# A change to a kernel

A Trainium2 kernel in Tile. Each change is traced through the code before it is run; then its result is given, and at the end why.

## The inputs

From the reference program:

~~~python
D_MODEL = 1024
BATCH = 1
SEQ = 256
DEPTH = 1
HEAD_DIM = 64
ROPE_THETA = 10000.0
NORM_EPS = 1e-6
NEG = -1e30
NSA_HEADS = 12
NSA_KV_GROUPS = 3
NSA_HPG = NSA_HEADS // NSA_KV_GROUPS
CMP_BLOCK = 32
CMP_STRIDE = 16
CMP_HIDDEN = 256
SLC_BLOCK = 64
SLC_TOPK = 16
WIN_SIZE = 512
SLC_Q_BLOCK = 64
WIN_Q_BLOCK = 128
DIL_PAIRS = ((128, 1), (512, 4), (2048, 16))
DIL_GROUPS = len(DIL_PAIRS)
DIL_HPG = 4
DIL_HEADS = DIL_GROUPS * DIL_HPG
DIL_NKEYS = max(w // d + 1 for w, d in DIL_PAIRS)
DIL_Q_BLOCK = 128
D_FF = 4 * D_MODEL
Q_A_COLS = NSA_HEADS * HEAD_DIM
KV_A_COLS = NSA_KV_GROUPS * HEAD_DIM
GATE_A_COLS = 3 * NSA_HEADS
QKV_B_COLS = DIL_HEADS * HEAD_DIM
IN_SIZES = (Q_A_COLS, KV_A_COLS, KV_A_COLS, KV_A_COLS, KV_A_COLS, KV_A_COLS, KV_A_COLS,
            GATE_A_COLS, QKV_B_COLS, QKV_B_COLS, QKV_B_COLS, D_MODEL, D_MODEL)
IN_COLS = sum(IN_SIZES)
SPLIT_POINTS = tuple(int(c) for c in np.cumsum(IN_SIZES)[:-1])
_drawn_inputs = setup_inputs
def setup_inputs(seed: int = 0) -> dict:
    key = jax.random.key(seed)
    ks = jax.random.split(key, 21)
    L = DEPTH
    def nrm(k, shape, scale):
        return scale * jax.random.normal(k, shape, jnp.float32)
    def gain(k, n):
        return 1.0 + 0.02 * jax.random.normal(k, (L, n), jnp.float32)
    return {
        "x": jax.random.normal(ks[0], (BATCH, SEQ, D_MODEL), jnp.float32),
        "norm1_g": gain(ks[1], D_MODEL),
        "w_in": nrm(ks[2], (L, D_MODEL, IN_COLS), D_MODEL ** -0.5),
        "q_norm_a": gain(ks[3], HEAD_DIM),
        "k_norm_cmp": gain(ks[4], HEAD_DIM),
        "k_norm_slc": gain(ks[5], HEAD_DIM),
        "k_norm_win": gain(ks[6], HEAD_DIM),
        "cmp_k_pos": nrm(ks[7], (L, CMP_BLOCK, HEAD_DIM), 0.2),
        "cmp_k_w1": nrm(ks[8], (L, CMP_BLOCK * HEAD_DIM, CMP_HIDDEN), (CMP_BLOCK * HEAD_DIM) ** -0.5),
        "cmp_k_w2": nrm(ks[9], (L, CMP_HIDDEN, HEAD_DIM), CMP_HIDDEN ** -0.5),
        "cmp_v_pos": nrm(ks[10], (L, CMP_BLOCK, HEAD_DIM), 0.2),
        "cmp_v_w1": nrm(ks[11], (L, CMP_BLOCK * HEAD_DIM, CMP_HIDDEN), (CMP_BLOCK * HEAD_DIM) ** -0.5),
        "cmp_v_w2": nrm(ks[12], (L, CMP_HIDDEN, HEAD_DIM), CMP_HIDDEN ** -0.5),
        "q_norm_b": gain(ks[13], HEAD_DIM),
        "k_norm_b": gain(ks[14], HEAD_DIM),
        "w_o_a": nrm(ks[15], (L, Q_A_COLS, D_MODEL), Q_A_COLS ** -0.5),
        "w_o_b": nrm(ks[16], (L, DIL_HPG * HEAD_DIM, D_MODEL), (DIL_HPG * HEAD_DIM) ** -0.5),
        "w_out": nrm(ks[17], (L, D_MODEL, D_MODEL), D_MODEL ** -0.5),
        "norm2_g": gain(ks[18], D_MODEL),
        "w_up": nrm(ks[19], (L, D_MODEL, D_FF), D_MODEL ** -0.5),
        "w_down": nrm(ks[20], (L, D_FF, D_MODEL), D_FF ** -0.5),
    }
def setup_inputs(seed=0):
    import zlib
    import numpy as np
    out = dict(_drawn_inputs(seed))
    spreads = {}
    factors = {'norm1_g': 8.0,
     'q_norm_a': 8.0,
     'k_norm_cmp': 21.825,
     'k_norm_slc': 8.0,
     'k_norm_win': 8.0,
     'cmp_k_pos': 4.916,
     'q_norm_b': 8.0,
     'k_norm_b': 8.0,
     'norm2_g': 9.471,
     'cmp_v_pos': 6.636}
    for name, (base, spread) in spreads.items():
        noise = np.random.default_rng([zlib.crc32(name.encode()), seed]).standard_normal(out[name].shape)
        drawn = base * np.exp(spread * noise) if base else spread * noise
        out[name] = __import__('jax').numpy.asarray(drawn.astype(out[name].dtype))
    for name, factor in factors.items():
        out[name] = (out[name] * factor).astype(out[name].dtype)
    return out
~~~

## The kernel

This version passes the check below.

~~~python
from contextlib import ExitStack
import concourse.bass as bass
import concourse.tile as tile
from concourse import mybir
from concourse._compat import with_exitstack
F32 = mybir.dt.float32
F32R = mybir.dt.float32r
BF16 = mybir.dt.bfloat16
AF = mybir.ActivationFunctionType
OP = mybir.AluOpType
AX = mybir.AxisListType
PSUM = bass.MemoryType.PSUM
S = 256
D_MODEL = 1024
DH = 64
EPS = 1e-6
NT = 2
NCMP = 15
CHUNKS = [("kv_c", 384), ("kv_s", 384), ("kv_w", 420), ("q_a0", 384), ("q_a1", 384),
          ("q_b0", 384), ("k_b0", 384), ("v_b0", 384), ("q_b1", 384), ("k_b1", 384), ("v_b1", 384)]
GATE_UNITS = 10
OB_AHEAD = 2
POOL_LO_END = 90
MASK_COLS = 272 + 144 + 384 + 768
D = {"qk": 1.4, "sm": 4, "pv": 1.6, "dqk": 1, "dsm": 2, "rope": 10, "turn": 0.8, "kvc": 1.5, "most": 3,
     "pool_lo": 5, "wbufs": 5, "ahead": 4, "extra": 18, "rbufs": 4, "copy": 3, "man": 0, "gpool": 0, "vpool": 1, "spool": 0, "phib": 3,
     "warm": 8, "cz": 4, "ch": 1, "ck": 4, "kneed": None}
PIECE = 840
def f(ap):
    return ap.bitcast(F32)
class Order:
    def __init__(self):
        self.clock = 0.0
        self.tasks = []
        self.events = set()
    def pe(self, us):
        self.clock += us
    def add(self, gen, delay=0.0):
        self.tasks.append([gen, self.clock + delay, None])
    def ready(self, t):
        if t[2] is not None:
            if t[2] not in self.events:
                return False
            t[2] = None
        return t[1] <= self.clock
    def step(self, t):
        r = next(t[0], self)
        if r is self:
            self.tasks.remove(t)
        elif isinstance(r, str):
            t[2] = r
        else:
            t[1] = self.clock + r
    def run_ready(self, most):
        for _ in range(most):
            t = next((t for t in self.tasks if self.ready(t)), None)
            if t is None:
                return
            self.step(t)
    def force(self):
        live = [t for t in self.tasks if t[2] is None or t[2] in self.events]
        assert live, [t[2] for t in self.tasks]
        t = min(live, key=lambda t: t[1])
        self.clock = max(self.clock, t[1])
        t[2] = None
        self.step(t)
    def pump(self, filler, most=2):
        for r in filler:
            if isinstance(r, str):
                while r not in self.events:
                    self.force()
            self.run_ready(most)
    def drain(self):
        while self.tasks:
            self.force()
@with_exitstack
def hybrid_layer(ctx: ExitStack, tc: tile.TileContext, A, out, dbg=None):
    nc = tc.nc
    const = ctx.enter_context(tc.tile_pool(name="const", bufs=1))
    raw_p = ctx.enter_context(tc.tile_pool(name="raw", bufs=D["rbufs"]))
    w_p = ctx.enter_context(tc.tile_pool(name="w", bufs=D["wbufs"]))
    big = ctx.enter_context(tc.tile_pool(name="big", bufs=1))
    tok = ctx.enter_context(tc.tile_pool(name="tok", bufs=2))
    att = ctx.enter_context(tc.tile_pool(name="att", bufs=2))
    ps = ctx.enter_context(tc.tile_pool(name="ps", bufs=2, space=PSUM))
    if D.get("man",1): ctx.enter_context(tc.manual_schedule(engines={mybir.EngineType.PE}))
    od = Order()
    pe = od.pe
    def t8(shape, dt, name):
        return big.tile(shape, dt, name=name, tag="t8", bufs=5)
    def n6(shape, dt, name):
        return big.tile(shape, dt, name=name, tag="n6", bufs=8)
    def bank(name, tag, bufs, dt=F32):
        return ps.tile([128, 512], dt, name=name, tag="bank", bufs=8)
    def acc_bank():
        return bank("acc", "acc", 2)
    def tp_bank(dt=F32):
        return bank("tp", "tp", 2, dt)
    pieces = []
    def halves(src, n):
        return [src[:, c:c + n] for c in range(0, src.shape[1], n)]
    def chunk_plan(c):
        name, n = CHUNKS[c]
        return [p for u in range(2) for p in halves(A[name][u], 2 * n)]
    def cell_plan(a, b):
        return [p for u in range(a, b) for p in halves(A["cells"][u], 768)]
    for c in range(3):
        pieces += chunk_plan(c)
    cw = [A["cw1"][:, c:min(8192, c + 768)] for c in range(0, 8192, 768)]
    for i in range(2):
        for q, p in enumerate(chunk_plan(3 + i)):
            pieces.append(p)
            pieces += [cw[n // 3] for n in range(i * 16 + q * 4, i * 16 + q * 4 + 4) if n % 3 == 0]
    pieces += cell_plan(0, GATE_UNITS)
    for c in range(5, len(CHUNKS)):
        pieces += chunk_plan(c)
    pieces += cell_plan(GATE_UNITS, 64)
    raws, parts = [], []
    taken = [0]
    def load_to(n):
        while len(raws) < min(n, len(pieces)):
            src = pieces[len(raws)]
            raw = raw_p.tile([128, PIECE], F32, name="raw", tag="raw")
            if len(raws) < 4:
                q = len(raws)
                nc.sync.dma_start(xk[:, :, q * 256:(q + 1) * 256], A["xk"][:, :, q * 256:(q + 1) * 256])
            nc.sync.dma_start(raw[:, :src.shape[1]], src)
            raws.append(raw)
    def split_to(n):
        most = min(n, len(pieces))
        while len(parts) < most:
            n = len(parts)
            load_to(n + 1)
            m = pieces[n].shape[1]
            src = raws[n][:, :m]
            if n < D["extra"] and n % 5 == 3:
                hi = att.tile([128, PIECE], F32R, name="wh", tag="P", bufs=4)
                lo = att.tile([128, PIECE], F32R, name="wl", tag="P", bufs=4)
            elif n < D["extra"] and n % 5 == 4:
                w = t8([128, 2, PIECE], F32R, "w2")
                hi, lo = w[:, 0], w[:, 1]
            else:
                hi = w_p.tile([128, PIECE], F32R, name="wh", tag="wh")
                lo = w_p.tile([128, PIECE], F32R, name="wl", tag="wl")
            nc.scalar.copy(hi[:, :m], src)
            p = D["pool_lo"]
            eng = nc.gpsimd if p and 4 <= n < POOL_LO_END and n % p == p - 1 else nc.vector
            eng.tensor_sub(lo[:, :m], src, f(hi[:, :m]))
            parts.append((hi, lo))
    def weights():
        i = taken[0]
        taken[0] += 1
        split_to(i + 1 + min(D["ahead"] + (3 if i < D["extra"] - 4 else 0), 1 + i))
        load_to(len(parts) + D["rbufs"])
        return parts[i]
    left = [0, None]
    def cell():
        if left[0] % 6 == 0:
            left[1] = weights()
        c = left[0] % 6 * 128
        left[0] += 1
        return [w[:, c:c + 128] for w in left[1]]
    ident = const.tile([128, 128], F32, name="ident")
    nc.sync.dma_start(ident, A["ident"])
    g12 = const.tile([128, 16], F32, name="g12")
    nc.sync.dma_start(g12, A["g12"])
    xk = t8([128, 2, 1024], F32, "xk")
    load_to(4)
    gr = n6([128, 2, 6, 64], F32, "gr")
    gsrc = A["gr"]
    nc.sync.dma_start(gr.rearrange("p a b c -> p (a b c)"),
                      bass.AP(tensor=gsrc.tensor, offset=gsrc.offset, ap=[[0, 128], [1, 768]]))
    rope = n6([128, NT, 2, 64], F32, "rope")
    nc.sync.dma_start(rope, A["rope"])
    ropec = const.tile([48, 2, 64], F32, name="ropec")
    nc.sync.dma_start(ropec, A["ropec"])
    posT = const.tile([128, 2, 16], F32, name="posT")
    nc.sync.dma_start(posT, A["posT"])
    cw2 = const.tile([128, 2, 2, 64], F32, name="cw2")
    nc.sync.dma_start(cw2, A["cw2"])
    rowm = const.tile([128, 1], F32, name="rowm")
    nc.sync.dma_start(rowm, A["rowm"])
    mask = const.tile([128, MASK_COLS], BF16, name="mask")
    nc.sync.dma_start(mask, A["mask"])
    identb = const.tile([128, 128], BF16, name="identb")
    nc.sync.dma_start(identb, A["identb"])
    nhalf = const.tile([128, 16], F32, name="nhalf")
    nc.gpsimd.memset(nhalf, -0.5)
    ones = const.tile([128, 128], F32, name="ones")
    nc.gpsimd.memset(ones, 1.0)
    warm = acc_bank()
    for i in range(D["warm"]):
        nc.tensor.matmul(warm[:, 0:128], ones, ones, start=True, stop=True)
    hT = [t8([128, 8, S], F32R, f"hT{i}") for i in range(2)]
    def turn_x(k):
        pt = tp_bank()
        for t in range(NT):
            nc.tensor.transpose(pt[:, t * 128:(t + 1) * 128], xk[:, t, k * 128:(k + 1) * 128], ident)
        nc.scalar.activation(hT[0][:, k], pt[:, 0:S], AF.Copy, scale=g12[:, k:k + 1])
        nc.vector.scalar_tensor_tensor(hT[1][:, k], pt[:, 0:S], g12[:, k:k + 1], f(hT[0][:, k]),
                                       op0=OP.mult, op1=OP.subtract)
    rs = const.tile([128, NT], F32, name="rs")
    idr = const.tile([128, 128], F32R, name="idr")
    ropeg = {}
    def setup():
        ss = const.tile([128, NT], F32, name="ss")
        for t in range(NT):
            junk = att.tile([128, 1024], F32, name="junk", tag="P", bufs=4)
            nc.scalar.activation(junk, xk[:, t], AF.Square, scale=1.0 / 32.0, accum_out=ss[:, t:t + 1])
        nc.vector.tensor_scalar(ss, ss, EPS, None, op0=OP.add)
        nc.gpsimd.tensor_tensor(rs, ss, nhalf[:, 0:NT], op=OP.pow)
        nc.vector.tensor_copy(idr, ident)
        for kind in (1, 2, 0, 3, 4):
            tab = const.tile([128, NT, 2, 64], F32, name=f"ropeg{kind}")
            for i in range(2):
                nc.gpsimd.tensor_mul(tab[:, :, i], rope[:, :, i],
                                     gr[:, i, kind][:, None, :].to_broadcast([128, NT, 64]))
            ropeg[kind] = tab
        tab = const.tile([48, 2, 64], F32, name="ropeg5")
        nc.gpsimd.tensor_mul(tab, ropec, gr[0:48, :, 5])
        ropeg[5] = tab
    def proj(n, post, need=None, first=False):
        acc = [acc_bank() for _ in range(NT)]
        for i in range(4):
            if first and i == 0:
                for k in range(2):
                    turn_x(k)
            hi, lo = weights()
            if first and i < 3:
                turn_x(2 * i + 2)
                turn_x(2 * i + 3)
            for t in range(NT):
                o = acc[t][:, :n]
                ts = slice(t * 128, (t + 1) * 128)
                for kk in range(2):
                    k = i * 2 + kk
                    c = slice(kk * n, (kk + 1) * n)
                    nc.tensor.matmul(o, hT[0][:, k, ts], hi[:, c], start=k == 0, stop=False)
                    nc.tensor.matmul(o, hT[0][:, k, ts], lo[:, c], start=False, stop=False)
                    nc.tensor.matmul(o, hT[1][:, k, ts], hi[:, c], start=False, stop=k == 7)
                pe(6 * n / 2400)
                if i == 3:
                    if t == 0 and need:
                        yield need
                    y = tok.tile([128, 420], F32, name="y", tag="y", bufs=3)
                    nc.scalar.activation(y[:, :n], o, AF.Copy, scale=rs[:, t:t + 1])
                    od.add(post(t, y))
                yield 0
    def normrope(y, h, kind, t, sumscale, eps):
        n = h * 64
        sq = tok.tile([128, 384], F32, name="sq", tag="sq", bufs=1)
        nc.scalar.activation(sq[:, :n], y, AF.Square, scale=sumscale)
        st = tok.tile([128, 2, 8], F32, name="st", tag="st", bufs=4)
        nc.vector.tensor_reduce(st[:, 0, :h], sq[:, :n].rearrange("p (h d) -> p h d", d=64), axis=AX.X, op=OP.add)
        nc.vector.tensor_scalar(st[:, 0, :h], st[:, 0, :h], eps, None, op0=OP.add)
        nc.gpsimd.tensor_tensor(st[:, 1, :h], st[:, 0, :h], nhalf[:, :h], op=OP.pow)
        tab = ropeg[kind]
        y4 = y.rearrange("p (h a d) -> p h a d", a=2, d=32)
        t2 = tok.tile([128, 384], F32, name="t2", tag="t2", bufs=1)
        s4 = tab[:, t, 1].rearrange("p (a d) -> p a d", a=2)
        for a in range(2):
            nc.gpsimd.tensor_mul(t2[:, :n].rearrange("p (h a d) -> p h a d", a=2, d=32)[:, :, a],
                                 y4[:, :, 1 - a], s4[:, None, a].to_broadcast([128, h, 32]))
        t1 = tok.tile([128, 384], F32, name="t1", tag="t1")
        nc.vector.tensor_mul(t1[:, :n].rearrange("p (h d) -> p h d", d=64),
                             y.rearrange("p (h d) -> p h d", d=64),
                             tab[:, t, 0][:, None, :].to_broadcast([128, h, 64]))
        nc.vector.tensor_add(t1[:, :n], t1[:, :n], t2[:, :n])
        v = t1[:, :n].rearrange("p (h d) -> p h d", d=64)
        nc.vector.tensor_mul(v, v, st[:, 1, :h][:, :, None].to_broadcast([128, h, 64]))
        return v
    copies = [0]
    def evac_copy(dst, src):
        copies[0] += 1
        if copies[0] % D["copy"]:
            nc.scalar.copy(dst, src)
        else:
            nc.vector.tensor_copy(dst, src)
    def turn(dst, src, m):
        pt = tp_bank(F32R)
        for i in range(m):
            nc.tensor.transpose(pt[:, i * 128:(i + 1) * 128], src[:, i].rearrange("p a d -> p (a d)"), idr)
        evac_copy(dst, f(pt[:, :m * 128]).rearrange("p (h c) -> p h c", c=128))
        pe(m * 0.11)
    def q_out(v, t, qd):
        ql = tok.tile([128, 6, 2, 64], F32R, name="ql", tag="qk", bufs=3)
        nc.scalar.copy(ql[:, :, 0], v)
        nc.vector.tensor_sub(ql[:, :, 1], v, f(ql[:, :, 0]))
        yield D["rope"]
        for a in range(0, 6, 3):
            turn(qd[:, a:a + 3, t * 128:(t + 1) * 128], ql[:, a:a + 3], 3)
            yield D["turn"]
    def k_out(v, h, dst):
        kd = [tok.tile([128, 6, 2, 64], F32R, name=f"kd{i}", tag="qk", bufs=3) for i in range(2)]
        vb = v[:, :, None, :].to_broadcast([128, h, 2, 64])
        nc.scalar.copy(kd[0][:, :h], vb)
        nc.vector.tensor_sub(kd[1][:, :h], vb, f(kd[0][:, :h]))
        yield D["rope"]
        for i in range(2):
            for a in range(0, h, 3):
                turn(dst(i, a), kd[i][:, a:a + 3], 3)
                yield D["turn"]
    def v_out(vt, y3):
        nc.scalar.copy(vt[:, :, 0], y3)
        (nc.gpsimd if D["vpool"] else nc.vector).tensor_sub(vt[:, :, 1], y3, f(vt[:, :, 0]))
    st_ = {}
    vC = const.tile([16, 3, 2, 64], F32R, name="vC")
    gates = const.tile([128, NT, 12, 3], F32, name="gates")
    KCOL = {(1, 0): 128, (1, 1): 0, (2, 0): 256, (2, 1): 400}
    def post_kvc(t, y):
        yield D["kvc"]
        for i in range(2):
            pt = tp_bank()
            for g in range(3):
                c = i * 192 + g * 64
                nc.tensor.transpose(pt[0:64, g * 128:(g + 1) * 128], y[:, c:c + 64], ident)
            pe(0.33)
            v = pt[0:64, 0:384].rearrange("p (g a b) -> p b g a", g=3, b=2)
            kv = st_["kvT"][i]
            nc.scalar.copy(kv[0:64, :, t * 64:(t + 1) * 64], v[:, 0])
            nc.vector.tensor_copy(kv[64:128, :, t * 64:(t + 1) * 64], v[:, 1])
            if t == 1:
                make_blk(i)
                od.events.add(f"blk{i}")
            yield 0.3
    def make_blk(i):
        b32 = att.tile([128, 16, 3, 16], F32, name="b32", tag="P", bufs=4)
        nc.gpsimd.memset(b32[:, :, :, 15], 0.0)
        src = st_["kvT"][i].rearrange("p g (c i) -> p i g c", i=8)
        for ih in range(2):
            nc.gpsimd.tensor_add(b32[:, ih * 8:(ih + 1) * 8, :, 0:15], src[:, :, :, ih:ih + 15],
                                 posT[:, i, ih * 8:(ih + 1) * 8][:, :, None, None].to_broadcast([128, 8, 3, 15]))
        bt = n6([128, 2, 16, 48], F32R, "blk")
        b3 = b32.rearrange("p i g c -> p i (g c)")
        nc.scalar.copy(bt[:, 0], b3)
        nc.vector.tensor_sub(bt[:, 1], b3, f(bt[:, 0]))
        st_[f"blk{i}"] = bt
    def cmp_mlp(i):
        yield f"blk{i}"
        blk = st_[f"blk{i}"]
        acc = bank("hacc", "pv", 1)
        o = acc[0:48, 0:256]
        for ii in range(16):
            n = i * 16 + ii
            if n % 3 == 0:
                st_["cw"] = weights()
            hi, lo = [w[:, n % 3 * 256:(n % 3 + 1) * 256] for w in st_["cw"]]
            nc.tensor.matmul(o, blk[:, 0, ii], hi, start=ii == 0, stop=False)
            nc.tensor.matmul(o, blk[:, 0, ii], lo, start=False, stop=False)
            nc.tensor.matmul(o, blk[:, 1, ii], hi, start=False, stop=ii == 15)
            pe(0.32)
            if ii % 2:
                yield 0
        z = n6([128, 256], F32, "z")[0:48]
        nc.scalar.copy(z, o)
        od.add(cmp_post(i, z))
    def cmp_post(i, z):
        a = tok.tile([48, 256], F32, name="za", tag="t1")
        nc.scalar.activation(a, z, AF.Square)
        nc.vector.tensor_scalar(a, a, 0.044715, 1.0, op0=OP.mult, op1=OP.add)
        nc.vector.tensor_mul(a, a, z)
        nc.scalar.activation(a, a, AF.Tanh, scale=0.7978845608028654)
        nc.vector.scalar_tensor_tensor(z, a, 1.0, z, op0=OP.add, op1=OP.mult)
        yield D["cz"]
        pt = tp_bank()
        for k in range(2):
            nc.tensor.transpose(pt[:, k * 48:(k + 1) * 48], z[:, k * 128:(k + 1) * 128], ident[0:48, 0:48])
        pe(0.2)
        hid = tok.tile([128, 2, 48], F32, name="hid", tag="hid", bufs=2)
        nc.scalar.activation(hid, pt[:, 0:96].rearrange("p (k c) -> p k c", k=2), AF.Copy, scale=0.5)
        yield D["ch"]
        po = tp_bank()
        if i == 0:
            for k in range(2):
                nc.tensor.matmul(po[0:48, 0:64], hid[:, k], cw2[:, 0, k], start=k == 0, stop=k == 1)
            pe(0.25)
            kc = tok.tile([48, 64], F32, name="kc", tag="hid", bufs=2)
            nc.scalar.copy(kc, po[0:48, 0:64])
            t1 = tok.tile([48, 2, 64], F32, name="kc1", tag="t1")
            st = tok.tile([48, 2], F32, name="kcs", tag="kcs", bufs=1)
            nc.scalar.activation(t1[:, 0], kc, AF.Square, scale=0.125, accum_out=st[:, 0:1])
            nc.vector.tensor_scalar(st[:, 0:1], st[:, 0:1], EPS, None, op0=OP.add)
            nc.gpsimd.tensor_tensor(st[:, 1:2], st[:, 0:1], nhalf[0:48, 0:1], op=OP.pow)
            tab = ropeg[5]
            nc.vector.tensor_mul(t1[:, 0], kc, tab[:, 0])
            for h in range(2):
                nc.vector.tensor_mul(t1[:, 1, h * 32:(h + 1) * 32], kc[:, (1 - h) * 32:(2 - h) * 32],
                                     tab[:, 1, h * 32:(h + 1) * 32])
            nc.vector.tensor_add(t1[:, 0], t1[:, 0], t1[:, 1])
            nc.vector.tensor_scalar(t1[:, 0], t1[:, 0], st[:, 1:2], None, op0=OP.mult)
            kd = [tok.tile([48, 2, 64], F32R, name=f"kcd{j}", tag=f"kcd{j}", bufs=1) for j in range(2)]
            vb = t1[:, 0][:, None, :].to_broadcast([48, 2, 64])
            nc.scalar.copy(kd[0], vb)
            nc.vector.tensor_sub(kd[1], vb, f(kd[0]))
            yield D["ck"]
            pt = tp_bank(F32R)
            for j in range(2):
                nc.tensor.transpose(pt[:, j * 48:(j + 1) * 48], kd[j].rearrange("p a d -> p (a d)"), idr[0:48, 0:48])
            pe(0.2)
            for j in range(2):
                nc.scalar.copy(st_["kT"][j][:, :, 384:400],
                               f(pt[:, j * 48:(j + 1) * 48]).rearrange("p (g c) -> p g c", g=3))
        else:
            for g in range(3):
                for k in range(2):
                    nc.tensor.matmul(po[0:16, g * 64:(g + 1) * 64], hid[:, k, g * 16:(g + 1) * 16], cw2[:, 1, k],
                                     start=k == 0, stop=k == 1)
            pe(0.7)
            y3 = po[0:16, 0:192].rearrange("p (g d) -> p g d", g=3)
            nc.scalar.copy(vC[:, :, 0], y3)
            nc.vector.tensor_sub(vC[:, :, 1], y3, f(vC[:, :, 0]))
        od.events.add(f"cmp{i}")
    def post_kv(kind):
        def run(t, y):
            v_out(st_["vSW"][:, kind - 1, t], y[:, 192:384].rearrange("p (g d) -> p g d", g=3))
            if kind == 2:
                gt = gates[:, t].rearrange("p h c -> p (h c)")
                nc.scalar.activation(gt, y[:, 384:420], AF.Exp, scale=-1.0)
                nc.vector.tensor_scalar(gt, gt, 1.0, None, op0=OP.add)
                nc.vector.reciprocal(gt, gt)
                if t == 0:
                    nc.vector.tensor_scalar(gates[:, 0, :, 0], gates[:, 0, :, 0], rowm, None, op0=OP.mult)
            v = normrope(y[:, 0:192], 3, kind, t, 0.125, EPS)
            off = KCOL[kind, t]
            yield from k_out(v, 3, lambda i, a: st_["kT"][i][:, a:a + 3, off:off + 128])
            od.events.add(f"k{kind}{t}")
        return run
    def post_q(kind, qd, name):
        def run(t, y):
            v = normrope(y[:, 0:384], 6, kind, t, 1.0, 64 * EPS)
            yield from q_out(v, t, qd(), )
            od.events.add(f"{name}{t}")
        return run
    def transpose_p(srcs, rows):
        n = len(srcs) * 128
        pt = tp_bank()
        for i, s in enumerate(srcs):
            nc.tensor.transpose(pt[0:rows, i * 128:(i + 1) * 128], s, ident)
        pe(0.11 * len(srcs))
        hi = att.tile([128, 512], F32R, name="phi", tag="phi", bufs=D["phib"])
        lo = att.tile([128, 512], F32R, name="plo", tag="plo", bufs=D["phib"])
        nc.scalar.copy(hi[0:rows, :n], pt[0:rows, :n])
        nc.vector.tensor_sub(lo[0:rows, :n], pt[0:rows, :n], f(hi[0:rows, :n]))
        return hi[0:rows, :n], lo[0:rows, :n]
    def pv(o, v, hi, lo, start, stop):
        nc.tensor.matmul(o, v[:, 0], hi, start=start, stop=False)
        nc.tensor.matmul(o, v[:, 0], lo, start=False, stop=False)
        nc.tensor.matmul(o, v[:, 1], hi, start=False, stop=stop)
        pe(hi.shape[1] * 3 / 2400)
    def store_y(o, npair, ncol, k0, c0):
        ov = o.rearrange("p (a b c) -> p b a c", b=2, c=ncol)
        y = st_["y"][:, k0:k0 + npair, c0:c0 + ncol]
        nc.scalar.copy(y[0:64], ov[:, 0])
        nc.vector.tensor_copy(y[64:128], ov[:, 1])
    def split_y(k0, k1):
        for k in range(k0, k1, 2):
            y = st_["y"][:, k:k + 2]
            nc.scalar.copy(st_["yT"][0][:, k:k + 2], y)
            nc.vector.tensor_sub(st_["yT"][1][:, k:k + 2], y, f(st_["yT"][0][:, k:k + 2]))
    def qk(o, q, ks, masks):
        for j in range(2):
            nc.tensor.matmul(o, q, ks[j], start=j == 0, stop=False)
        for n, (a, b, m) in enumerate(masks):
            nc.tensor.matmul(o[:, a:b], identb, mask[:, m:m + b - a], start=False, stop=n == len(masks) - 1)
        pe(o.shape[1] * 2.5 / 2400)
    def nsa(g, t):
        b = 2 * g + t
        if b >= 1:
            yield f"nsa_qk{b - 1}"
        if b >= 2:
            yield f"nsa{b - 2}"
        for e in (f"k1{t}", f"k2{t}", f"qa{g * 4 // 6}{t}", f"qa{(g * 4 + 3) // 6}{t}", "cmp0"):
            yield e
        PP = [att.tile([128, 2, 528], F32, name="P", tag="P", bufs=4) for _ in range(2)]
        nm = att.tile([128, 4, 3], F32, name="nm", tag="nm", bufs=2)
        den = att.tile([128, 4, 3], F32, name="den", tag="den", bufs=2)
        w = 256 if t else 128
        kT = [p[:, g] for p in st_["kT"]]
        def q(r):
            h = g * 4 + r
            return st_["qa"][h // 6][:, h % 6, t * 128:(t + 1) * 128]
        def expo(r, seg, src, dst):
            nc.scalar.activation(dst, src, AF.Exp, bias=nm[:, r, seg:seg + 1], scale=1.0,
                                 accum_out=den[:, r, seg:seg + 1])
        def negmax(dst, src, axis=AX.X):
            nc.vector.tensor_reduce(dst, src, axis=axis, op=OP.max, negate=True)
        for pair in range(2):
            P = PP[pair]
            r0 = pair * 2
            if t == 0:
                for r in (r0, r0 + 1):
                    sp = bank("sp", "s", 3)
                    qk(sp[:, 0:272], q(r), [k[:, 128:400] for k in kT], [(0, 272, 0)])
                    negmax(nm[:, r, 1:3], sp[:, 0:256].rearrange("p (s k) -> p s k", s=2))
                    negmax(nm[:, r, 0:1], sp[:, 256:272])
                    expo(r, 1, sp[:, 0:128], P[:, r % 2, 0:128])
                    expo(r, 2, sp[:, 128:256], P[:, r % 2, 128:256])
                    expo(r, 0, sp[:, 256:272], P[:, r % 2, 512:528])
                    yield D["qk"]
            else:
                sa = bank("sa", "s", 3)
                for r in (r0, r0 + 1):
                    o = sa[:, r % 2 * 256:(r % 2 + 1) * 256]
                    qk(o, q(r), [k[:, 0:256] for k in kT], [(0, 128, 0)])
                negmax(nm[:, r0:r0 + 2, 1], sa.rearrange("p (h k) -> p h k", h=2))
                for r in (r0, r0 + 1):
                    expo(r, 1, sa[:, r % 2 * 256:(r % 2 + 1) * 256], P[:, r % 2, 0:256])
                yield D["qk"]
                for r in (r0, r0 + 1):
                    sp = bank("sp", "s", 3)
                    qk(sp[:, 0:272], q(r), [k[:, 256:528] for k in kT], [(128, 272, 272)])
                    s2 = sp[:, 0:288].rearrange("p (b k) -> p b k", b=2)[:, :, 0:128]
                    negmax(nm[:, r, 2:3], s2, AX.XY)
                    negmax(nm[:, r, 0:1], sp[:, 128:144])
                    expo(r, 2, s2, P[:, r % 2, 256:512].rearrange("p (b k) -> p b k", b=2))
                    expo(r, 0, sp[:, 128:144], P[:, r % 2, 512:528])
                    yield D["qk"]
            rr = slice(r0, r0 + 2)
            nc.vector.reciprocal(den[:, rr], den[:, rr])
            nc.vector.tensor_mul(den[:, rr], den[:, rr], gates[:, t, g * 4 + r0:g * 4 + r0 + 2])
            if D["spool"]:
                nc.gpsimd.tensor_mul(P[:, :, 0:w], P[:, :, 0:w], den[:, rr, 1:2].to_broadcast([128, 2, w]))
            else:
                for r in (r0, r0 + 1):
                    nc.vector.tensor_scalar(P[:, r % 2, 0:w], P[:, r % 2, 0:w], den[:, r, 1:2], None, op0=OP.mult)
            nc.gpsimd.tensor_mul(P[:, :, w:2 * w], P[:, :, w:2 * w], den[:, rr, 2:3].to_broadcast([128, 2, w]))
            nc.gpsimd.tensor_mul(P[:, :, 512:528], P[:, :, 512:528], den[:, rr, 0:1].to_broadcast([128, 2, 16]))
        od.events.add(f"nsa_qk{b}")
        yield D["sm"]
        yield "cmp1"
        if b:
            yield f"nsa{b - 1}"
        vS, vW = st_["vSW"][:, 0], st_["vSW"][:, 1]
        segs = [(0, vS[:, 0, g], 128), (128, vW[:, 0, g], 128)]
        if t:
            segs = [(0, vS[:, 1, g], 128), (128, vS[:, 0, g], 128), (256, vW[:, 0, g], 128), (384, vW[:, 1, g], 128)]
        segs.append((512, vC[:, g], 16))
        o = None
        prev = None
        for n, (c, v, rows) in enumerate(segs):
            cur = transpose_p([PP[r // 2][:, r % 2, c:c + rows] for r in range(4)], rows)
            if prev:
                if o is None:
                    o = bank("pvo", "pv", 1)[0:64]
                pv(o, prev[1], *prev[0], n == 1, False)
            prev = (cur, v)
            yield D["pv"]
        pv(o, prev[1], *prev[0], False, True)
        store_y(o, 2, 128, 2 * g, t * 128)
        od.events.add(f"nsa{b}")
    def post_dk(half):
        def run(t, y):
            v = normrope(y[:, 0:384], 6, 4, t, 0.125, EPS)
            yield from k_out(v, 6, lambda i, a: st_[f"dk{half}"][i][:, a:a + 3, t * 128:(t + 1) * 128])
            od.events.add(f"dk{half}{t}")
        return run
    def post_dv(half):
        def run(t, y):
            v_out(st_[f"dv{half}"][:, t], y[:, 0:384].rearrange("p (h d) -> p h d", d=64))
            od.events.add(f"dv{half}{t}")
            return
            yield
        return run
    def dil(half):
        for e in [f"{n}{half}{t}" for n in ("dq", "dk", "dv") for t in range(NT)]:
            yield e
        yield "nsa5"
        if half:
            yield "dil0"
        dq, dk, dv = st_[f"dq{half}"], st_[f"dk{half}"], st_[f"dv{half}"]
        po = bank("dpo", "pv", 1)
        PS = []
        for sl in range(2):
            P = [att.tile([128, 1 + t, 384], F32, name=f"P{t}", tag="P", bufs=4) for t in range(2)]
            PS.append(P)
            for t in range(NT):
                n = t + 1
                nm = att.tile([128, 4], F32, name="dnm", tag="dnm", bufs=2)
                den = att.tile([128, 4], F32, name="dden", tag="dden", bufs=2)
                sps = []
                for kt in range(n):
                    sp = bank("dsp", "s", 3)[:, 0:384]
                    sps.append(sp)
                    for g in range(3):
                        h = sl * 3 + g
                        for j in range(2):
                            nc.tensor.matmul(sp[:, g * 128:(g + 1) * 128], dq[:, h, t * 128:(t + 1) * 128],
                                             dk[j][:, h, kt * 128:(kt + 1) * 128], start=j == 0 and g == 0, stop=False)
                    c = 416 + (t + kt) * 384
                    nc.tensor.matmul(sp, identb, mask[:, c:c + 384], start=False, stop=True)
                    pe(0.6)
                    nc.vector.tensor_reduce(nm[:, kt:kt + 1], sp, axis=AX.X, op=OP.max, negate=True)
                if t:
                    nc.vector.tensor_tensor(nm[:, 0:1], nm[:, 0:1], nm[:, 1:2], op=OP.min)
                for kt in range(n):
                    nc.scalar.activation(P[t][:, kt], sps[kt], AF.Exp, bias=nm[:, 0:1], scale=1.0,
                                         accum_out=den[:, kt:kt + 1])
                if t:
                    nc.vector.tensor_add(den[:, 0:1], den[:, 0:1], den[:, 1:2])
                nc.vector.reciprocal(den[:, 2:3], den[:, 0:1])
                nc.vector.tensor_scalar(P[t], P[t], den[:, 2:3], None, op0=OP.mult)
                yield D["dqk"]
        yield D["dsm"]
        prev = None
        for sl in range(2):
            P = PS[sl]
            for g in range(3):
                c = slice(g * 128, (g + 1) * 128)
                cur = transpose_p([P[0][:, 0, c], P[1][:, 0, c], P[1][:, 1, c]], 128)
                if prev:
                    dpv(po, dv, *prev)
                prev = (cur, sl, g)
                yield D["pv"]
        dpv(po, dv, *prev)
        store_y(po[0:64], 1, 256, 6 + half, 0)
        od.events.add(f"dil{half}")
    def dpv(po, dv, p, sl, g):
        hi, lo = p
        h = sl * 3 + g
        o = po[0:64, sl * 256:(sl + 1) * 256]
        pv(o, dv[:, 0, h], hi[:, 0:256], lo[:, 0:256], g == 0, False)
        pv(o[:, 128:256], dv[:, 1, h], hi[:, 256:384], lo[:, 256:384], False, g == 2)
    def kts(a):
        return [[p[:, k] for k in range(8)] for p in a]
    def mm3(o, a, k, start, stop):
        hi, lo = cell()
        nc.tensor.matmul(o, hi, a[0][k], start=start, stop=False)
        nc.tensor.matmul(o, hi, a[1][k], start=False, stop=False)
        nc.tensor.matmul(o, lo, a[0][k], start=False, stop=stop)
        pe(0.32)
    rb = const.tile([128, S], F32, name="rb")
    def make_rb():
        dgs = []
        for t in range(NT):
            dg = tok.tile([128, 128], F32, name="dg", tag="t2", bufs=1)
            nc.vector.tensor_scalar(dg, ident, rs[:, t:t + 1], None, op0=OP.mult)
            yield 1.5
            pb = tp_bank()
            nc.tensor.matmul(pb[:, 0:128], ones, dg, start=True, stop=True)
            pe(0.22)
            nc.scalar.copy(rb[:, t * 128:(t + 1) * 128], pb[:, 0:128])
    def gate_proj(j0, j1):
        if j0 == 0:
            st_["sg"] = [t8([128, 4, 2, S], F32, f"sg{i}") for i in range(2)]
        for j in range(j0, j1):
            acc = acc_bank()
            for k in range(8):
                mm3(acc[:, 0:S], kts(hT), k, k == 0, k == 7)
                if k in (2, 5):
                    yield 0
            v = st_["sg"][j // 8][:, j // 2 % 4, j % 2]
            if D["gpool"]:
                nc.scalar.copy(v, acc[:, 0:S])
                nc.gpsimd.tensor_mul(v, v, rb)
            else:
                nc.vector.tensor_mul(v, acc[:, 0:S], rb)
            yield 0
    def oa_proj():
        yield "nsa5"
        st_["yT"] = [t8([128, 8, S], F32R, f"yT{i}") for i in range(2)]
        split_y(0, 6)
        yield "dil0"
        st_["ma"] = [t[:, k] for t in [n6([128, 4, S], F32, f"ma{i}") for i in range(2)] for k in range(4)]
        for j in range(8):
            acc = acc_bank()
            for k in range(6):
                mm3(acc[:, 0:S], kts(st_["yT"]), k, k == 0, k == 5)
                if k == 2:
                    yield 0
            nc.scalar.copy(st_["ma"][j], acc[:, 0:S])
            yield 0
    def pump(g):
        od.pump(g, D["most"])
    kv = n6([128, 2, 3, 128], F32, "kvT")
    st_["kvT"] = [kv[:, 0], kv[:, 1]]
    def start():
        g = proj(384, post_kvc, first=True)
        yield next(g)
        setup()
        yield from g
    pump(start())
    st_["kT"] = [n6([128, 3, 528], F32R, f"kT{i}") for i in range(2)]
    st_["vSW"] = n6([128, 2, NT, 3, 2, 64], F32R, "vSW")
    pump(proj(384, post_kv(1)))
    pump(proj(420, post_kv(2)))
    od.add(make_rb())
    st_["qa"] = [n6([128, 6, S], F32R, f"qa{i}") for i in range(2)]
    st_["y"] = t8([128, 8, S], F32, "y")
    def zipped(i):
        a = proj(384, post_q(0, lambda: st_["qa"][i], f"qa{i}"))
        b = cmp_mlp(i)
        yield next(b)
        for _ in range(4):
            for g in (a, a, b, b):
                r = next(g, None)
                if r is not None:
                    yield r
        for g in (a, b):
            yield from g
    pump(zipped(0))
    for g in range(3):
        for t in range(NT):
            od.add(nsa(g, t))
    for half in range(2):
        od.add(dil(half))
    pump(zipped(1))
    def dil_proj(half):
        st_[f"dq{half}"] = n6([128, 6, S], F32R, f"dq{half}")
        pump(proj(384, post_q(3, lambda: st_[f"dq{half}"], f"dq{half}")))
        st_[f"dk{half}"] = [n6([128, 6, S], F32R, f"dk{half}{i}") for i in range(2)]
        pump(proj(384, post_dk(half), D["kneed"]))
        st_[f"dv{half}"] = n6([128, NT, 6, 2, 64], F32R, f"dv{half}")
        pump(proj(384, post_dv(half), "nsa5"))
    GJ = GATE_UNITS * 12 // 8
    pump(gate_proj(0, GJ))
    dil_proj(0)
    dil_proj(1)
    pump(gate_proj(GJ, 16))
    pump(oa_proj())
    od.drain()
    split_y(6, 8)
    sg = st_["sg"]
    for h in range(4):
        v = sg[h // 2][:, h % 2 * 2:h % 2 * 2 + 2]
        nc.scalar.activation(v, v, AF.Sigmoid)
    mcells = [t[:, k] for t in [n6([128, 6, S], F32R, f"mT{i}") for i in range(3)] for k in range(6)]
    mT = [mcells[0:16:2], mcells[1:16:2]]
    x1 = t8([128, 8, S], F32, "x1")
    nc.sync.dma_start(x1, A["xT"])
    h2 = [t8([128, 8, S], F32R, f"h2{i}") for i in range(2)]
    sq = att.tile([128, 2, S], F32, name="sqs", tag="P", bufs=4)
    def ob(j):
        acc = acc_bank()
        for k in range(2):
            mm3(acc[:, 0:S], kts(st_["yT"]), 6 + k, k == 0, k == 1)
        mm = tok.tile([128, 2, S], F32, name="mm", tag="y", bufs=3)
        nc.gpsimd.tensor_mul(mm[:, 0], st_["ma"][j], sg[j // 4][:, j % 4, 0])
        nc.vector.tensor_mul(mm[:, 1], acc[:, 0:S], sg[j // 4][:, j % 4, 1])
        nc.vector.tensor_add(mm[:, 0], mm[:, 0], mm[:, 1])
        nc.scalar.copy(mT[0][j], mm[:, 0])
        nc.vector.tensor_sub(mT[1][j], mm[:, 0], f(mT[0][j]))
    def residual(j, acc):
        nc.vector.tensor_add(x1[:, j], acc[:, 0:S], x1[:, j])
        nc.scalar.activation(h2[0][:, j], x1[:, j], AF.Copy, scale=g12[:, 8 + j:9 + j])
        nc.vector.scalar_tensor_tensor(h2[1][:, j], x1[:, j], g12[:, 8 + j:9 + j], f(h2[0][:, j]),
                                       op0=OP.mult, op1=OP.subtract)
        if j == 0:
            nc.gpsimd.tensor_mul(sq[:, 0], x1[:, j], x1[:, j])
        else:
            nc.gpsimd.tensor_mul(sq[:, 1], x1[:, j], x1[:, j])
            nc.gpsimd.tensor_add(sq[:, 0], sq[:, 0], sq[:, 1])
    for j in range(OB_AHEAD):
        ob(j)
    accs = [acc_bank() for _ in range(6)]
    for k in range(8):
        for j in range(6):
            mm3(accs[j][:, 0:S], mT, k, k == 0, k == 7)
        if k + OB_AHEAD < 8:
            ob(k + OB_AHEAD)
    for j in range(6):
        residual(j, accs[j])
    for j in (6, 7):
        acc = acc_bank()
        for k in range(8):
            mm3(acc[:, 0:S], mT, k, k == 0, k == 7)
        residual(j, acc)
    uT = [[], []]
    for i in range(10):
        n = 6 if i < 8 else 8
        ut = (n6 if i < 8 else t8)([128, n, S], F32R, f"u{i}")
        for k in range(n):
            uT[k % 2].append(ut[:, k])
    rb2 = const.tile([128, S], F32, name="rb2")
    for j in range(32):
        acc = acc_bank()
        for k in range(8):
            mm3(acc[:, 0:S], kts(h2), k, k == 0, k == 7)
        r = tok.tile([128, S], F32, name="r", tag="t1")
        nc.scalar.activation(r, acc[:, 0:S], AF.Relu)
        nc.gpsimd.tensor_mul(r, r, r)
        nc.scalar.copy(uT[0][j], r)
        nc.vector.tensor_sub(uT[1][j], r, f(uT[0][j]))
        if j == 3:
            pb = tp_bank()
            nc.tensor.matmul(pb[:, 0:S], ones, sq[:, 0], start=True, stop=True)
            nc.vector.tensor_scalar(rb2, pb[:, 0:S], 1.0 / D_MODEL, EPS, op0=OP.mult, op1=OP.add)
            nc.vector.reciprocal(rb2, rb2)
    for j in range(8):
        acc = acc_bank()
        for k in range(32):
            mm3(acc[:, 0:S], uT, k, k == 0, k == 31)
        o = tok.tile([128, S], F32, name="o", tag="y", bufs=3)
        nc.vector.tensor_mul(o, acc[:, 0:S], rb2)
        nc.vector.tensor_add(o, o, x1[:, j])
        nc.sync.dma_start(out[:, j], o)
def _constants(np):
    import ml_dtypes
    half = DH // 2
    ex = -np.arange(half, dtype=np.float32) / np.float32(half)
    inv = np.power(10000.0, ex.astype(np.float64)).astype(np.float32)
    def table(pos):
        ang = (np.asarray(pos, np.float32)[:, None] * inv[None, :]).astype(np.float64)
        c, s = np.cos(ang).astype(np.float32), np.sin(ang).astype(np.float32)
        return np.stack([np.concatenate([c, c], 1), np.concatenate([-s, s], 1)], 1)
    rope = table(np.arange(S)).reshape(NT, 128, 2, 64).transpose(1, 0, 2, 3)
    cend = np.arange(NCMP) * 16 + 31
    ropec = np.zeros((3, 16, 2, 64), np.float32)
    ropec[:, :NCMP] = table(cend)[None]
    t = np.arange(S)
    low = np.float32(-1e30)
    def m(ok):
        return np.where(ok, np.float32(0), low)
    key = np.arange(S)
    d = t[:, None] - key[None, :]
    causal = d >= 0
    ce = np.concatenate([cend, [1 << 20]])
    cm = ce[None, :] <= t[:, None]
    dil = [causal & (d <= 128), causal & (d % 4 == 0), causal & (d % 16 == 0)]
    cols = [m(causal[:128, :128]), m(causal[:128, :128]), m(cm[:128]), m(cm[128:]), m(causal[:128, :128])]
    for a, b in ((0, 0), (1, 0), (1, 1)):
        for g in range(3):
            cols.append(m(dil[g][a * 128:(a + 1) * 128, b * 128:(b + 1) * 128]))
    mask = np.concatenate(cols, 1).astype(ml_dtypes.bfloat16)
    return {
        "rope": rope, "ropec": ropec.reshape(48, 2, 64), "mask": mask,
        "ident": np.eye(128, dtype=np.float32), "identb": np.eye(128).astype(ml_dtypes.bfloat16),
        "rowm": (np.arange(128) >= 31).astype(np.float32)[:, None],
    }
def _layout(np, a):
    d = _constants(np)
    x = a["x"][0]
    d["xT"] = x.T.reshape(8, 128, S).transpose(1, 0, 2)
    d["xk"] = x.reshape(NT, 128, D_MODEL).transpose(1, 0, 2)
    d["g12"] = np.concatenate([a["norm1_g"][0].reshape(8, 128).T, a["norm2_g"][0].reshape(8, 128).T], 1)
    rows = [a[n][0] for n in ("q_norm_a", "k_norm_slc", "k_norm_win", "q_norm_b", "k_norm_b", "k_norm_cmp")]
    d["gr"] = np.concatenate(rows + [np.concatenate([r[32:], r[:32]]) for r in rows])
    w = a["w_in"][0]
    def cols(c):
        n = c.shape[1]
        return c.reshape(2, 4, 128, n).transpose(0, 2, 1, 3).reshape(2, 128, 4 * n)
    d["kv_c"] = cols(w[:, 768:1152])
    d["kv_s"] = cols(w[:, 1152:1536])
    d["kv_w"] = cols(w[:, 1536:1956])
    d["q_a0"] = cols(w[:, 0:384])
    d["q_a1"] = cols(w[:, 384:768])
    for name, c0 in (("q_b", 1956), ("k_b", 2724), ("v_b", 3492)):
        b = w[:, c0:c0 + 768].reshape(D_MODEL, 3, 4, 64).transpose(0, 2, 1, 3).reshape(D_MODEL, 768)
        d[name + "0"] = cols(b[:, :384])
        d[name + "1"] = cols(b[:, 384:])
    def cells(b):
        K, N = b.shape
        return b.reshape(K // 128, 128, N // 128, 128).transpose(2, 0, 1, 3)
    ga, gb = cells(w[:, 4260:5284]), cells(w[:, 5284:6308])
    gate = np.stack([ga, gb], 1)
    oa, ob = cells(a["w_o_a"][0]), cells(a["w_o_b"][0])
    wo = cells(a["w_out"][0])
    mix = [ob[:OB_AHEAD]]
    for k in range(8):
        mix.append(wo[:6, k])
        if k + OB_AHEAD < 8:
            mix.append(ob[k + OB_AHEAD])
    mix.append(wo[6:])
    order = [gate, oa] + mix + [cells(a["w_up"][0]), cells(a["w_down"][0])]
    blocks = np.concatenate([b.reshape(-1, 128, 128) for b in order])
    d["cells"] = blocks.reshape(64, 12, 128, 128).transpose(0, 2, 1, 3).reshape(64, 128, 1536)
    c1 = np.stack([a["cmp_k_w1"][0], a["cmp_v_w1"][0]])
    d["cw1"] = c1.reshape(32, 128, 256).transpose(1, 0, 2).reshape(128, 8192)
    c2 = np.stack([a["cmp_k_w2"][0], a["cmp_v_w2"][0]])
    d["cw2"] = c2.reshape(2, 2, 128, 64).transpose(2, 0, 1, 3)
    p = np.stack([a["cmp_k_pos"][0], a["cmp_v_pos"][0]])
    d["posT"] = p.reshape(2, 16, 128).transpose(2, 0, 1)
    return {k: np.ascontiguousarray(v) for k, v in d.items()}
def kernel(**inputs):
    import numpy as np
    import concourse.bacc as bacc
    from concourse.bass_utils import run_bass_kernel_spmd
    arrays = _layout(np, {k: np.asarray(v) for k, v in inputs.items()})
    arrays = {f"in_{k}": v for k, v in arrays.items()}
    nc = bacc.Bacc("TRN2", target_bir_lowering=False, num_devices=1)
    aps = {k[3:]: nc.dram_tensor(k, v.shape, mybir.dt.from_np(v.dtype), kind="ExternalInput").ap()
           for k, v in arrays.items()}
    out = nc.dram_tensor("out_x", (128, 8, S), F32, kind="ExternalOutput").ap()
    with tile.TileContext(nc, schedule_with_timeline_sim=True) as tc:
        hybrid_layer(tc, aps, out)
    r = run_bass_kernel_spmd(nc, [arrays], core_ids=[0])
    got = r.results[0]["out_x"]
    return np.ascontiguousarray(np.asarray(got).transpose(2, 1, 0)).reshape(1, S, D_MODEL)
~~~

## The check

Each version is built for the chip and then run in the instruction-level simulator with its race detector on. The run must end, and the outputs must be finite and agree with the reference within bounds. A version can fail by a data race, a semaphore race, a deadlock, NaN or inf, wrong values, a read of memory that it has not written, or a refusal by the build. The simulator fills memory that was never written with NaN and refuses most reads of bytes that still belong to an earlier tile. Tile gives a tile its slot at its first write; tiles of one tag take their slots in the order in which the code first writes them, while other ready work may be reordered; a deadlock over slots is found when the kernel is built.

## Change 1, to the kernel above

~~~diff
--- before.py
+++ after.py
@@ -356,18 +356,20 @@
         od.add(cmp_post(i, z))
     def cmp_post(i, z):
         a = tok.tile([48, 256], F32, name="za", tag="t1")
-        nc.scalar.activation(a, z, AF.Square)
-        nc.vector.tensor_scalar(a, a, 0.044715, 1.0, op0=OP.mult, op1=OP.add)
-        nc.vector.tensor_mul(a, a, z)
-        nc.scalar.activation(a, a, AF.Tanh, scale=0.7978845608028654)
-        nc.vector.scalar_tensor_tensor(z, a, 1.0, z, op0=OP.add, op1=OP.mult)
+        nc.scalar.activation(a, z, AF.Square, scale=0.044715 ** 0.5)
+        nc.vector.scalar_tensor_tensor(a, a, 1.0, z, op0=OP.add, op1=OP.mult)
+        nc.vector.tensor_scalar(a, a, -50.0, None, op0=OP.max)
+        nc.scalar.activation(a, a, AF.Exp, scale=-1.5957691216057308)
+        nc.vector.tensor_scalar(a, a, 1.0, None, op0=OP.add)
+        nc.vector.reciprocal(a, a)
+        nc.vector.tensor_mul(z, z, a)
         yield D["cz"]
         pt = tp_bank()
         for k in range(2):
             nc.tensor.transpose(pt[:, k * 48:(k + 1) * 48], z[:, k * 128:(k + 1) * 128], ident[0:48, 0:48])
         pe(0.2)
         hid = tok.tile([128, 2, 48], F32, name="hid", tag="hid", bufs=2)
-        nc.scalar.activation(hid, pt[:, 0:96].rearrange("p (k c) -> p k c", k=2), AF.Copy, scale=0.5)
+        nc.scalar.copy(hid, pt[:, 0:96].rearrange("p (k c) -> p k c", k=2))
         yield D["ch"]
         po = tp_bank()
         if i == 0:
~~~

### Trace

1. The diff, in order.
 - The Square of `z` into `a` gains `scale=0.044715 ** 0.5`. It touches `za` (tag `t1`, [48, 256]) and `z`.
 - `tensor_scalar` and `tensor_mul` on `a` give way to one `scalar_tensor_tensor(a, a, 1.0, z, add, mult)`.
 - A new `tensor_scalar(a, a, -50.0, None, op0=OP.max)` is added.
 - Tanh becomes `AF.Exp` with scale -1.5957691216057308.
 - New `tensor_scalar` (+1.0) and `reciprocal` run on `a` in place.
 - `z` is now written by `tensor_mul(z, z, a)` instead of `scalar_tensor_tensor`.
 - `hid` is written by `nc.scalar.copy` instead of a Copy activation with scale 0.5. No tag, shape, bank or tile count changes.

2. Algebra. The old chain gives a = z², then 0.044715z²+1, then p = z(1+0.044715z²), then T = tanh(0.79788456p), then z(1+T), halved at `hid`. The new chain gives a = (0.21146z)² = 0.044715z², because the Trainium skill's ScalarE page states `func(scale * in + bias)`, so the scale is inside the square. Then (a + 1.0)·z = p. The identity is 0.5(1+tanh(u)) = 1/(1+exp(-2u)), with 2u = 2·0.7978845608028654·p = 1.5957691216057308·p. That is exactly the new constant, with the sign negated as needed.

3. Is the 0.5 dropped once and only once? The old z was doubled, and `scale=0.5` undid it. The new z·sigmoid is not doubled, and `nc.scalar.copy(hid, ...)` applies no factor. `hid` is the only reader of the transposed bank `pt`, and after `cmp_post` nothing else reads this `z`. Both i = 0 and i = 1 take this path, so K and V get the same correct value. Check at z = 1: p = 1.044715, exp(-1.66712) = 0.1888, 1/1.1888 = 0.8412. The old form gives tanh(0.83356) = 0.6824 and 0.5·1.6824 = 0.8412. They are equal.

4. Can Exp overflow for a very negative p? After the max, p ≥ -50, so the exponent is at most 79.79 and exp gives about 4.5e34, under 3.4e38. Adding 1.0 leaves that value. The reciprocal is about 2.2e-35, above the smallest normal 1.2e-38. With p = -50, z is near -9.7, and the product is about -2e-34, against a true value of essentially zero. For z = -30, p = -1237 is clamped, and the product is about -7e-34. At large positive p, exp goes to 0, the sum is 1, the reciprocal 1 and z passes unchanged. No infinity arises, and the denominator is never 0.

5. Is the clamp on the correct side and in the correct place? The Exp scale is negative, so the overflow comes from negative p. `OP.max` with -50.0 bounds p from below, before the Exp. The order is therefore right. The immediate is fp32, and the form `tensor_scalar(x, x, c, None, op0=...)` carries one operation only.

6. Precision. The k side is normalised and then multiplied by a large gain (`k_norm_cmp` times 21.825), so the logits magnify errors in `hid`. The old form had 1+T, with cancellation at negative p. The new form has 1+exp and a reciprocal, each rounding relatively. The skill's ScalarE page gives an exp error of up to 165 ULP on [1,2) on the chip, about 2e-5 relative, and tanh a budget of 4 ULP. If the simulator's Exp is at fp32 accuracy the error is near 1e-7. Even at 2e-5 relative, the sigmoid moves by at most sig(1-sig)·2e-5 = 5e-6. The error is independent per hidden unit and is averaged over 256 units. The scores then move by perhaps 1e-3 for logits in the hundreds, a small softmax shift in one of three gated branches. This remains a mild doubt, not a failure.

7. In-place operands. `scalar_tensor_tensor(a, a, 1.0, z)` has out equal to in0 with the same pattern, and in1 = `z`. Its two SBUF inputs are `a`, a [48, 256] tile starting at partition 0, and `z` = `n6([128, 256])[0:48]`, also starting at 0. They share a quadrant, so the hang condition on two inputs from different quadrants does not arise. `tensor_mul(z, z, a)` has the same starts and a complete overlap of out and in0. The new single-source operations (`max`, `+1.0`) may enter a two-port mode, but source and destination are identical element by element, and each port rewrites only positions it has itself read. No shifted overlap exists.

8. Ordering. The chain is ScalarE Square, VectorE twice, ScalarE Exp, VectorE three times, then the PE transpose of `z`. Every step names `a` or `z` as a tile operand, so the read-after-write dependencies are tracked and semaphores come with them, same-engine ones included. The Square reads `z` after `nc.scalar.copy(z, o)` in `cmp_mlp`, as before. Is the write of `z` by the last `tensor_mul` ordered against the earlier read by `scalar_tensor_tensor`? Both are accesses of one tracked tile, and `a` chains them as well.

9. Slots. `za` is first written by the Square and last read by `tensor_mul(z, z, a)`. Formerly the last read was the `scalar_tensor_tensor` at the same place before `yield D["cz"]`. No other `t1` tile is first written between these lines, so the two-slot ring sees the same sequence. For i = 0, `kc1` takes `t1` later, when `za` already has its last reader behind it. The `pe()` calls and the yields are unchanged, so the generator order, the PSUM bank order and the weights order stay identical. No cycle is introduced.

10. The `hid` copy. The source `pt[:, 0:96]` viewed as [128, 2, 48] is fp32 PSUM, fully written by two transposes of [48, 128] into columns 0:48 and 48:96. ScalarE may read PSUM and write SBUF. The destination is [128, 2, 48] fp32, the same shape. All bytes of `a` are written by the Square before the new reads, over the full [48, 256].

11. Activation functions. `AF.Exp` is used already for gates and scores. The skill lists tanh and exp in `exp_and_others`. Removing Tanh leaves no dependent line.

12. Weighing. No fault was found in algebra, range, operands, order or slots. The riskiest new access is the Exp over `a`, which could overflow. It is closed by `tensor_scalar(a, a, -50.0, None, op0=OP.max)` directly before it, which bounds the result near 4.5e34. The residual doubt is the amplification of exp rounding by the large key gains, estimated as small. The forecast is a pass.

Verdict before the run: it passes the check (chance of passing: 95 in 100).

### Result

The version passed the check.

## Why change 1 passed

A near version produced NaN or inf:

~~~text
NonfiniteError: dt.float32@za_824_set:[[256, 48], [1, 256]]_acted has 1177 nonfinite elements, 9.578450520833332%
~~~

From that version to this one:

~~~diff
--- before.py
+++ after.py
@@ -357,7 +357,7 @@
     def cmp_post(i, z):
         a = tok.tile([48, 256], F32, name="za", tag="t1")
-        nc.scalar.activation(a, z, AF.Square)
-        nc.vector.tensor_scalar(a, a, 0.044715, 1.0, op0=OP.mult, op1=OP.add)
-        nc.vector.tensor_mul(a, a, z)
+        nc.scalar.activation(a, z, AF.Square, scale=0.044715 ** 0.5)
+        nc.vector.scalar_tensor_tensor(a, a, 1.0, z, op0=OP.add, op1=OP.mult)
+        nc.vector.tensor_scalar(a, a, -50.0, None, op0=OP.max)
         nc.scalar.activation(a, a, AF.Exp, scale=-1.5957691216057308)
         nc.vector.tensor_scalar(a, a, 1.0, None, op0=OP.add)
~~~

The likeliest break was the range of the new `AF.Exp`. Its scale is -1.5957691216057308, so fp32 overflow (exponent above about 88.7) comes at p below about -55.6, which is z below about -10.1. The inputs reach that: `norm1_g` is multiplied by 8, and `cmp_mlp` applies no norm before its product, so z has a spread of roughly 8.

`nc.vector.tensor_scalar(a, a, -50.0, None, op0=OP.max)` stands directly before the Exp and holds its exponent at 79.79, a result near 4.5e34. Adding 1.0 and taking the reciprocal stay finite and normal, and the product with z is a few times 1e-34 in size, where the true GELU value is negligible.

The near version computes the same p by `tensor_scalar` and `tensor_mul` but has no max. Its message names the `za` tile, [48, 256], after an activation (`_acted`), with 1177 nonfinite elements; 1177 of 12288 is the printed 9.578 %. A spread near 8 puts about a tenth of z below -10.1, which agrees. The Square rewrite leaves p unchanged, so the clamp is the line that matters. The deciding rule, the fp32 range of Exp, comes from arithmetic on the code, and the message confirms that nonfinite results are refused. What the chip does with such an inf is not run.

The trace in hindsight. The forecast was right. Step 4 decided it: it bounded the exponent at 79.79 and followed the value through the sum, reciprocal and product; step 5 confirmed the side and place of the clamp. Recounted, 4.5e34, 2.2e-35, p = -1237 at z = -30, and 0.8412 at z = 1 all hold. Step 6's score shift of "perhaps 1e-3" rested on a guess; the pass settles that the simulator's error stays within bounds, but not the chip's Exp accuracy, which is not run. The trace treated overflow as possible without estimating z; the near version shows it does occur on these inputs.

To carry over. When 0.5(1+tanh(u)) is rewritten as 1/(1+exp(-2u)), estimate the argument's range from the input scales, and where the exponent can pass about 88, check that a clamp on the side that makes the exponent positive stands before the Exp and keeps it below that.
